# A change to a kernel

A Trainium2 kernel in raw Bass. Each change is traced through the code before it is run; then its result is given, and at the end why.

## The inputs

From the reference program:

~~~python
D_MODEL = 1024
BATCH = 1
SEQ = 512
DEPTH = 1
FOURIER_GROUPS = 4
FOURIER_WIDTH = D_MODEL // 2
FOURIER_GROUP_DIM = FOURIER_WIDTH // FOURIER_GROUPS
MLA_HEADS = 8
QK_NOPE_DIM = 64
QK_ROPE_DIM = 32
V_HEAD_DIM = (D_MODEL // 2) // MLA_HEADS
Q_LORA_RANK = 384
KV_LORA_RANK = 256
Q_BLOCK = 128
ROPE_THETA = 10000.0
D_FF = 2816
NORM_EPS = 1e-6
N_ADA = 9
W_IN_COLS = FOURIER_WIDTH + Q_LORA_RANK + KV_LORA_RANK + QK_ROPE_DIM + 2 * D_MODEL
SPLIT_1 = FOURIER_WIDTH
SPLIT_2 = SPLIT_1 + Q_LORA_RANK
SPLIT_3 = SPLIT_2 + KV_LORA_RANK
SPLIT_4 = SPLIT_3 + QK_ROPE_DIM
HEAD_DIM = 64
NSA_HEADS = 8
NSA_KV = 2
DSA_HEADS = 8
IDX_HEADS = 4
IDX_DIM = 64
CMP_LEN = 32
CMP_STRIDE = 16
CMP_HIDDEN = 2 * HEAD_DIM
SLC_LEN = 64
SLC_TOPN = 16
WIN = 512
DSA_TOPK = 256
D_FF_2 = 4 * D_MODEL
D_MIX = (NSA_HEADS + DSA_HEADS) * HEAD_DIM
EPS = 1e-6
SLC_Q_BLOCK = 16
NEG = -1e30
NSA_COLS = [NSA_HEADS * HEAD_DIM] + [NSA_KV * HEAD_DIM] * 6 + [NSA_HEADS * 3]
D_IN = sum(IN_COLS)
def setup_inputs(seed=0):
    out = dict(first_inputs(seed))
    for name, value in second_inputs(seed + 1).items():
        if name != "x":
            out[name + "_2"] = value
    return out
def setup_inputs(seed=0):
    import zlib
    import numpy as np
    out = dict(_drawn_inputs(seed))
    spreads = {}
    factors = {'ada_b': 4.127,
     'ffn1_norm': 8.0,
     'mix_norm': 8.0,
     'q_norm': 8.0,
     'w_q_up': 8.0,
     'kv_norm': 8.0,
     'w_kv_up': 4.817,
     'w_mla_out': 4.517,
     'ffn2_norm': 8.0,
     'b_ada_2': 3.469,
     'g_pre_mix_2': 4.467,
     'g_post_mix_2': 8.0,
     'g_pre_ffn_2': 8.0,
     'g_post_ffn_2': 8.0,
     'cmp_pe_k_2': 8.0,
     'cmp_pe_v_2': 56.514,
     'cmp_w1_k_2': 3.105,
     'cmp_w2_k_2': 3.165}
    for name, (base, spread) in spreads.items():
        noise = np.random.default_rng([zlib.crc32(name.encode()), seed]).standard_normal(out[name].shape)
        drawn = base * np.exp(spread * noise) if base else spread * noise
        out[name] = __import__('jax').numpy.asarray(drawn.astype(out[name].dtype))
    for name, factor in factors.items():
        out[name] = (out[name] * factor).astype(out[name].dtype)
    return out
~~~

## The kernel

This version passes the check below. Parts that the changes do not touch are left out, as marked.

~~~python
from contextlib import ExitStack
import numpy as np
import concourse.bass as bass
from concourse import mybir
F32 = mybir.dt.float32
F32R = mybir.dt.float32r
I32 = mybir.dt.int32
ALU = mybir.AluOpType
ACT = mybir.ActivationFunctionType
AX = mybir.AxisListType.X
P = 128
D = 1024
T = 512
NC = D // P
NQ = T // P
HT = T // 2
# ... lines 17 to 20 left out
QK = NOPE + ROPE_1
NSA_HEADS, NSA_KV, HD = 8, 2, 64
# ... lines 23 to 30 left out
SLOT = 2048
# ... lines 32 to 34 left out
PT_SLOT = 3 * PT_ROW + 512
# ... lines 36 to 44 left out
FFN_TILES = 2 * sum(ITERS) + 16
W_FFN1 = 0
W_MIX = W_FFN1 + FFN_TILES
# ... lines 48 to 54 left out
W_OUT = W_MLA + 2
W_FFN2 = W_OUT + 4
# ... lines 57 to 67 left out
ADA_START = len(START_STEPS)
# ... lines 69 to 74 left out
V_PE = 256
A_FFN1, A_MIX, A_FFN2, A_PREMIX, A_POSTMIX, A_PREFFN, A_POSTFFN, A_G1, A_G3 = range(0, 72, 8)
X_INIT, X_F1A, X_F1B, X_MIX, X_F2A, X_F2B, X_FINAL, X_ATT, X_END = range(0, 72, 8)
# ... lines 78 to 105 left out
def build(nc, a, out):
    ctx = ExitStack()
    base = -(-nc.sbuf_base // 512) * 512
    used = [base]
    def place(name, shape, dt=F32, at=None):
        n = 4 * int(np.prod(shape[1:]))
        if at is None:
            at = used[0]
            used[0] += -(-n // 32) * 32
        return nc.alloc_sbuf_tensor_at(name, shape, dt, offset=at)
    def sem(name):
        return ctx.enter_context(nc.semaphore(name))
    raw = place("raw", [P, 2, SLOT])
    w_hi = place("w_hi", [P, 2, SLOT], F32R)
    w_lo = place("w_lo", [P, 2, SLOT], F32R)
    xT = place("xT", [P, NC, T])
    h_hi = place("h_hi", [P, NC, T], F32R)
    h_lo = place("h_lo", [P, NC, T], F32R)
    tt = place("tt", [P, 2, T])
    sq = place("sq", [P, 2, T])
    rb = place("rb", [P, T])
    sq_sum = place("sq_sum", [P, T])
    std = place("std", [P, T])
    ones = place("ones", [P, P])
    kst = place("kst", [P, K_COLS])
    vec = place("vec", [P, 320])
    mod = place("mod", [P, 120])
    fac = place("fac", [P, 72])
    cT = place("cT", [P, 2, NC])
    xx = std[:, 2 * P:3 * P]
    warm = place("warm", [P, 1])
    tile_rows = vec[:, 121:122]
    x_sums = std[:, 3 * P:3 * P + NQ]
# ... lines 139 to 144 stand in the diff
    def at(kb):
        assert arena + kb * KB <= end, kb
        return int(arena + kb * KB)
# ... lines 148 to 151 left out
    g_hi = place("g_hi", [P, 16, T], F32R, at=at(0))
    g_lo = place("g_lo", [P, 16, T], F32R, at=at(32))
    sg = place("sg", [P, 2, T], at=at(64))
# ... lines 155 to 160 stand in the diff
    lat = place("lat", [P, 5, T], at=at(36))
    kr_raw = place("kr_raw", [QK, T], at=at(86))
    sq_sum2 = place("sq_sum2", [P, T], at=at(88))
# ... lines 164 to 227 left out
    ps = ctx.enter_context(nc.psum_tensor("ps", [P, 8, 512], F32))
    B_ADA, B_NORM, B_NORM2 = 4, 5, 6
# ... lines 230 to 232 left out
    ROWS_Q = P // NQ
    SCALED_BANKS = {1: (6, 7), 2: (6, 7), 3: (2, 3), 4: (4, 7)}
    def scaled(i, m):
        return ps[:, SCALED_BANKS[i][m % 2]] if i else tt[:, m % 2]
    def norm_bank(i):
        return B_NORM2 if i == 5 else B_NORM
# ... lines 239 to 241 left out
    raw_in = [sem("raw_in0"), sem("raw_in1")]
    hi_done = sem("hi_done")
    split_done = sem("split_done")
    tile_used = sem("tile_used")
# ... lines 246 to 253 left out
    x_ready, y_ready = sem("x_ready"), sem("y_ready")
    n_tr = sem("norm_turned")
    n_sq, n_acc, n_sum, n_std, n_inv, n_rb = (sem(f"norm_{s}") for s in ("sq", "acc", "sum", "std", "inv", "rb"))
    l_sq, l_acc, l_sum, l_std, l_inv, l_rb = (sem(f"lat_{s}") for s in ("sq", "acc", "sum", "std", "inv", "rb"))
    h_t, h_hi_done, h_lo_done = sem("h_t"), sem("h_hi_done"), sem("h_lo_done")
# ... lines 259 to 264 stand in the diff
    q_ev = sem("q_ev")
    win_mm, win_hi, win_free = sem("win_mm"), sem("win_hi"), sem("win_free")
    u_half, u_folded, u_low = sem("u_half"), sem("u_folded"), sem("u_low")
# ... lines 268 to 275 left out
        sem(s) for s in ("gate_mm", "gate_done", "yb_mm", "yb_read", "yb_sum", "yb_hi", "yb_lo"))
# ... lines 277 to 287 left out
    wo2_mm = sem("wo2_mm")
    ident = kst[:, K_ID:K_ID + P]
# ... lines 290 to 296 stand in the diff
        return ON_DVE * (i - 1 - (i > N_PREFFN)) + m + 1
    def last_added(i):
        return added(i - 1 if i == N_PREFFN else i, ON_DVE - 1)
# ... lines 300 to 304 left out
    def tile_plan():
# ... lines 306 to 330 left out
        def parts(*names):
            loads, c = [], 0
            for name, n in names:
                first = I2[name] if isinstance(name, str) else I2[name[0]] + name[1]
# ... lines 335 to 352 left out
    arrived = {}
    for n in range(N_TILES):
        loads_before[n % 2] += len(plan[n][0]) if n in plan else 1
        arrived[n] = 16 * loads_before[n % 2]
# ... lines 357 to 368 left out
    def slot(t, n, kc, cols):
        room = t[:, n % 2] if t is raw else split_room(n)[t is w_lo]
        return room[:, 0:kc * cols].rearrange("p (k c) -> p k c", c=cols)
# ... lines 372 to 375 left out
        for iters in ITERS:
# ... lines 377 to 380 left out
    def signal(ins, s, i, per, tiles=1):
        ins.then_inc(tile_used, tiles) if i % per == per - 1 else ins.then_inc(s, 1)
    def wait_product(eng, s, i, per, n0, tiles=1, before=0):
# ... lines 384 to 393 left out
    def wait_rot2(eng, i):
        if ROT2[i][1]:
            eng.wait_ge(tile_used, ROT2[i][0] + 1)
        else:
            eng.wait_ge(rp_mm, 4 + sum(1 - last for _, last in ROT2[:i + 1]))
    @block.sync
    def _(sp):
        sp.dma_start(kst[:, 0:P], a["kst"][:, 0:P]).then_inc(id_in, 16)
        x_rows = a["x"].rearrange("o (c p) d -> p (o c) d", p=P)
        for c in range(NQ):
            sp.dma_start(x_nat[:, c], x_rows[:, c]).then_inc(x_in[c], 16)
# ... lines 405 to 407 left out
        def load_ada(s):
            w, c = ada_rows(s)
            if s < ADA_START + 2:
                sp.wait_ge(row_summed, (1, 4)[s - ADA_START])
            else:
                sp.wait_ge(ada_summed, s - 1 - ROWS)
            sp.dma_start(ada[:, s % 2], w[:, :, c:c + 256]).then_inc(ada_in[s % 2], 16)
# ... lines 415 to 420 stand in the diff
            if not first:
                sp.wait_ge(split_done, n0 + 2 * i + u - 1)
            src = w[:, :, bass.ds((i + it0) * 256, 256)]
            sp.dma_start(slot(raw, n0 + u, NC, 256), src).then_inc(raw_in[(n0 + u) % 2], 16)
        def load_down(n0, w, k0, kc, j, u):
            n = n0 + 2 * j + u
            sp.wait_ge(split_done, n - 1)
            sp.dma_start(slot(raw, n, kc, 256), w[:, k0 + u * kc:k0 + u * kc + kc, 256 * j:256 * j + 256]).then_inc(raw_in[n % 2], 16)
        for i in range(2):
            halves, gate_w, up_w, down_w = ffn_tiles(i)
            for half, (n0, it0, iters) in enumerate(halves):
                i0 = 0
                s0 = (ADA_START, ADA_START + 16, 38, 50)[2 * i + half]
                if n0 == 0:
                    load_gu(0, 0, gate_w, 0, 0, first=True)
                    for q, s in enumerate(START_STEPS):
                        w, c = ada_rows(s)
                        if q == 7:
                            sp.wait_ge(row_summed, 1)
                        sp.dma_start(start_ada(q), w[:, :, c:c + 256]).then_inc(start_in[q], 16)
                        if q == 1:
                            load_gu(0, 0, up_w, 0, 1, first=True)
                    load_gu(0, 1, gate_w, 0, 0)
                    load_ada(s0)
                    load_ada(s0 + 1)
                    sp.dma_start(kst[:, P:K_COLS], a["kst"][:, P:K_COLS]).then_inc(kst_in, 16)
                    load_gu(0, 1, up_w, 0, 1)
# ... lines 448 to 454 stand in the diff
                        s = s0 + u
# ... lines 456 to 461 stand in the diff
                        load_down(n0 + 2 * iters, down_w, 2 * it0, kc, j, u)
                    if i == 0 and j % 2 == 0:
                        for u in range(2):
                            load_ada(s0 + 2 * iters + j + u)
            if i == 0:
                for n in range(W_MIX, W_FFN2):
                    load_tile(n)
            else:
                for n in range(W_IN2, W_FFN3):
                    load_tile(n)
                    if n == W_CMP[0]:
                        for j, name in enumerate(("cmp_w2_k_2", "cmp_w2_k_2", "cmp_w2_v_2")):
                            sp.wait_ge(split_done, n)
                            sp.dma_start(w2sb[:, j, :], a[name].rearrange("o p d -> p (o d)")).then_inc(w2_in, 16)
        up_w, down_w = w2d(a["w_up_2"]), w2d(a["w_down_2"])
        for half in range(2):
# ... lines 478 to 531 left out
    def turned(t):
        first = PT_SLOT * (2 * (t // 8 % 2) + t % 2)
# ... lines 534 to 541 left out
    def _(pool):
# ... lines 543 to 604 left out
        scaled = [0]
# ... lines 606 to 622 left out
        for half in range(2):
# ... lines 624 to 632 left out
    def _(pe):
# ... lines 634 to 637 left out
        def group(o, n, kc, cols, c0, m, xh, xl, k0=0, start=True, stop=True, middle=None):
            wh, wl = slot(w_hi, n, kc, cols), slot(w_lo, n, kc, cols)
# ... lines 640 to 645 left out
        def pair_of_groups(banks, n, h_ready, first_done=None, high_first=False, middle=None):
            wh, wl = slot(w_hi, n, NC, 256), slot(w_lo, n, NC, 256)
            for k in range(NC):
                if middle is not None and k == NC // 2:
                    middle()
                if high_first:
                    pe.wait_ge(h_hi_done, h_ready + k + 1)
                    for m in range(2):
                        c = slice(P * m, P * m + P)
                        pe.matmul(ps[:, banks[m]], wh[:, k, c], h_hi[:, k], start=k == 0, stop=False)
                        pe.matmul(ps[:, banks[m]], wl[:, k, c], h_hi[:, k], start=False, stop=False)
                pe.wait_ge(h_lo_done, h_ready + k + 1)
                for m in range(2):
                    c = slice(P * m, P * m + P)
                    if high_first:
                        last = pe.matmul(ps[:, banks[m]], wh[:, k, c], h_lo[:, k], start=False, stop=k == NC - 1)
                    else:
                        last = mm3(ps[:, banks[m]], wh[:, k, c], wl[:, k, c], h_hi[:, k], h_lo[:, k], k == 0, k == NC - 1)
                    if first_done is not None and k == NC - 1 and m == 0:
                        last.then_inc(first_done, 1)
            return last
# ... lines 667 to 680 left out
        def norm_sum(i):
            if i:
                pe.wait_ge(n_std, i)
            bank, plain = norm_bank(i), ones[:, 0:ROWS_Q]
            pe.wait_ge(n_acc, last_added(i))
            quarter_sums(bank, sq_sum2 if i == N_FINAL_PRE else sq_sum, plain, True, False)
            for m in range(ON_DVE, NC):
                if m == NC - 1 and i in IDLE_NORMS:
                    idle_products(4, 0)
                pe.wait_ge(n_sq, squared(i, m))
                weight = gain2[:, m:m + 1].broadcast_to([P, ROWS_Q]) if i == N_FINAL_PRE else plain
                last = quarter_sums(bank, sq[:, m % 2], weight, False, m == NC - 1)
            last.then_inc(n_sum, 1)
        def columns_spread(bank):
            for c in range(NQ):
                last = pe.matmul(ps[:, bank, P * c:P * c + P], rb[:, c:c + 1].broadcast_to([P, P]), ident,
                                 start=True, stop=True)
            return last
        def norm_turn(i):
            pe.wait_ge(n_std, i + 1)
            pe.transpose(ps[:, norm_bank(i), P:2 * P], std[:, 0:P], ident).then_inc(n_tr, 1)
        def norm_spread(i):
            if i == N_POSTMIX:
                pe.wait_ge(n_inv, i + 1)
                spread(norm_bank(i), rb[:, 0:P]).then_inc(n_rb, 1)
            else:
                if i in IDLE_NORMS:
                    idle_products(2, 0)
                norm_turn(i)
                if i in IDLE_NORMS:
                    idle_products(2, 0)
                pe.wait_ge(n_inv, i + 1)
                columns_spread(norm_bank(i)).then_inc(n_rb, 1)
                if i in IDLE_NORMS:
                    idle_products(7, 0)
        def final_sum():
            quarter_sums(B_NORM2, sq_sum, ones[:, 0:ROWS_Q], True, False)
            for m in range(ON_DVE, NC):
                last = quarter_sums(B_NORM2, sq[:, m % 2], ones[:, 0:ROWS_Q], False, m == NC - 1)
            last.then_inc(f_sum, 1)
# ... lines 721 to 726 stand in the diff
                pe.wait_ge(ada_rows_ev, i + (s - ADA_START) // 2)
            for q in range(NQ):
                last = pe.matmul(ps[ROWS_Q * q:ROWS_Q * q + ROWS_Q, B_ADA, 0:P], ones[:, 0:ROWS_Q],
                                 ada_sum[:, q // 2, P * (q % 2):P * (q % 2) + P], start=True, stop=True)
            last.then_inc(ada_mm, 2)
        pe.wait_ge(id_in, 16)
        for i in range(2 * NQ):
# ... lines 734 to 736 left out
            if i >= 4:
                pe.wait_ge(x_ready, X_INIT + i - 3)
# ... lines 739 to 776 left out
        def first_products(u, k):
            wh, wl = slot(w_hi, u, NC, 256), slot(w_lo, u, NC, 256)
# ... lines 779 to 813 left out
        def gate_up(i, half, it):
            f = ffn[i]
            n0, it0, iters = ffn_tiles(i)[0][half]
            x0 = ((X_F1A, X_F1B), (X_F2A, X_F2B))[i][half]
            s0 = (ADA_START, ADA_START + 16, 38, 50)[2 * i + half]
            for u in range(2):
                pe.wait_ge(split_done, it * 2 + (n0 + u + 1))
# ... lines 821 to 827 stand in the diff
            halves = ffn_tiles(i)[0]
            for half, (n0, it0, iters) in enumerate(halves):
                s0 = (ADA_START, ADA_START + 16, 38, 50)[2 * i + half]
                x0 = ((X_F1A, X_F1B), (X_F2A, X_F2B))[i][half]
                first = i == 0 and half == 0
                if first:
                    pe.wait_ge(split_done, 3)
                    pe.wait_ge(f["silu"], 2 + START)
                    pair_of_groups((0, 1), 2, 0).then_inc(tile_used, 1)
                    pe.wait_ge(mod_read, 4)
                    ada_pair(s0)
                    pe.wait_ge(split_done, 4)
                    pe.wait_ge(f["hid"], 2 + START)
                    pair_of_groups((2, 3), 3, 0).then_inc(tile_used, 1)
                    pe.wait_ge(split_done, 5)
                    pe.wait_ge(f["silu"], 4 + START)
                    pair_of_groups((0, 1), 4, 0, middle=lambda: ada_pair(s0 + 2)).then_inc(tile_used, 1)
                    pe.wait_ge(split_done, 6)
# ... lines 846 to 852 stand in the diff
                with pe.Fori(0, 2) as jj:
                    for jo in range(2):
                        pe.wait_ge(x_ready, jj * 4 + (x0 + 2 * jo - 2))
                        for u in range(2):
                            if i == 0 and jo == 1 and u == 1:
                                ada_pair(s0 + 2 * iters, jj)
                            n = n1 + 2 * jo + u
                            pe.wait_ge(split_done, jj * 4 + (n + 1))
                            pe.wait_ge(f["hid"], 2 * it0 + iters * (u + 1) + START)
                            for m in range(2):
                                last = group(ps[:, 2 * jo + m], n, iters, 256, P * m, P, g_hi, g_lo,
                                             k0=iters * u, start=u == 0, stop=u == 1)
                                if u == 1 and m == 0:
# ... lines 866 to 873 stand in the diff
            return group(ps[0:m, g % 4], n, kc, cols, c0, m, xh, xl)
        g = 0
        for j, outs in enumerate((((0, P), (P, P)), ((0, P), (P, P)), ((0, P), (64, QK)), ((0, P), (P, P)), ((0, P), (P, P)))):
# ... lines 877 to 884 stand in the diff
                    for i, (b, s) in enumerate(((B_NORM, sq_sum), (B_NORM2, sq_sum2))):
                        pe.wait_ge(l_acc, (3, 5)[i])
                        quarter_sums(b, s, ones[:, 0:ROWS_Q], True, True).then_inc(l_sum, 1)
                if g == 9:
                    pe.wait_ge(l_inv, 1)
                    spread(B_NORM, rb[:, 2 * P:3 * P])
                    spread(B_NORM2, rb[:, 3 * P:4 * P]).then_inc(l_rb, 1)
# ... lines 892 to 895 left out
        pe.wait_ge(split_done, n + 1)
        ch, cl = slot(w_hi, n, 1, 256)[:, 0], slot(w_lo, n, 1, 256)[:, 0]
        def along_d(gr):
            pe.wait_ge(win_free, g + gr - 3)
# ... lines 900 to 924 left out
        for j in range(2):
            n = W_FO + j
            pe.wait_ge(split_done, n + 1)
            wh, wl = slot(w_hi, n, 4, 512), slot(w_lo, n, 4, 512)
# ... lines 929 to 1034 left out
        for i in range(8):
            n = W_MLA + i // 4
            if i % 4 == 0:
                pe.wait_ge(split_done, n + 1)
            pe.wait_ge(gate_done, 13 + i) if i < 4 else pe.wait_ge(yb_read, i - 3)
            signal(group(ps[:, i % 4], n, 4, 512, P * (i % 4), P, o_hi, o_lo), yb_mm, i, 4)
        pe.wait_ge(split_done, W_OUT + 1)
        pe.wait_ge(yb_read, 6)
        wh, wl = slot(w_hi, W_OUT, NC, 256), slot(w_lo, W_OUT, NC, 256)
        for k in range(NC):
            pe.wait_ge(yb_lo, k + 1)
            for i in range(2):
                c = slice(P * i, P * i + P)
                last = mm3(ps[:, i], wh[:, k, c], wl[:, k, c], h_hi[:, k], h_lo[:, k], k == 0, k == NC - 1)
                if k == NC - 1:
                    signal(last, wo_mm, i, 2)
        for i in range(2, 8):
            n = W_OUT + i // 2
            if i % 2 == 0:
# ... lines 1054 to 1061 stand in the diff
        norm_spread(N_FINAL_PRE)
        r = [0]
        def proj(n, half, middle=None):
            i = ROT1 + r[0]
            if r[0] == 2:
                pe.wait_ge(n_std, N_FINAL_PRE + 1)
# ... lines 1068 to 1073 left out
        def next_tile(n):
            pe.wait_ge(split_done, n + 1)
# ... lines 1076 to 1078 left out
        signal(pair_of_groups((1, 0), n, 24, rp_mm, high_first=True), rp_mm, 1, 2)
# ... lines 1080 to 1124 left out
        def compress(j):
# ... lines 1126 to 1128 left out
            wh, wl = slot(w_hi, n, 16, P), slot(w_lo, n, 16, P)
# ... lines 1130 to 1236 left out
        plain = ones[:, 0:ROWS_Q]
# ... lines 1238 to 1257 left out
        def four_groups(n, h_ready):
            def products(k, u):
                wh, wl = slot(w_hi, n + u, NC, 256), slot(w_lo, n + u, NC, 256)
# ... lines 1261 to 1279 left out
        for half in range(2):
# ... lines 1281 to 1333 left out
    def norm_squares(act, i, ready, first, src, chunks=range(NC)):
        for m in chunks:
            act.wait_ge(ready, first + m + 1)
            if m >= 2:
                act.wait_ge(n_acc, added(i, m - 2))
            elif i > 1:
                act.wait_ge(n_acc, last_added(i - 1))
            act.activation(sq[:, m % 2], src[:, m], ACT.Square).then_inc(n_sq, 1)
    def norm_root(act, i):
        act.wait_ge(n_sum, i + 1)
        if i:
# ... lines 1345 to 1353 stand in the diff
        def rows(v, lo, n, r, c=0):
            src = v.rearrange("o (m p) -> (o m) p", p=P) if len(v.shape) == 2 else v.rearrange("(m p) -> m p", p=P)
# ... lines 1356 to 1368 left out
        act.activation(cT[:, 0, :], cT[:, 0, :], ACT.Silu).then_inc(c_ready, 1)
# ... lines 1370 to 1376 left out
        act.activation(std[:, 0:NQ], x_sums, ACT.Sqrt, scale=1.0 / D, bias=eps[:, 0:1]).then_inc(n_std, 1)
        for pair in range(4):
# ... lines 1379 to 1381 left out
            act.copy(ada_sum[:], ps[:, 7].rearrange("p (a b) -> p a b", a=2)).then_inc(row_ready, 1)
            mod_high(act, 0, 0, chunks=(2 * pair, 2 * pair + 1))
        def ada_columns(s, i=0):
            act.wait_ge(ada_mm, i * 2 + (s + 2))
            act.wait_ge(mod_in, i * (16 * NQ) + (MOD_START + 8 * NQ * (s - ADA_START)))
            act.copy(ada_rows, ps[:, B_ADA, 0:P]).then_inc(ada_rows_ev, 1)
            act.wait_ge(ada_rows_ev, i + ((s - ADA_START) // 2 + 1))
            for q in range(NQ):
                c = 2 * s + q
                dst = mod[:, c:c + 1] if isinstance(i, int) else mod[:, bass.ds(i * 4 + c, 1)]
                act.dma_start(dst, ada_rows[ROWS_Q * q:ROWS_Q * q + 1, :]).then_inc(mod_in, 16)
        def run_ffn(i):
# ... lines 1394 to 1400 stand in the diff
                        act.activation(sg[:, m], ps[:, m], ACT.Silu).then_inc(f["silu"], 1)
                    ada_columns(s0, it)
                if i == 0 and half == 0:
                    for v in range(2):
                        ada_columns(s0 + 2 * iters + 2 * v)
# ... lines 1406 to 1414 stand in the diff
                root_table(act)
# ... lines 1416 to 1421 stand in the diff
            act.wait_ge(l_acc, j - 1) if j >= 2 else act.wait_ge(n_sum, 2)
            act.activation(sq[:, j % 2], lat[:, j], ACT.Square).then_inc(l_sq, 1)
        def fold_high(j):
            wait_product(act, win_mm, 6 + j, 2, W_MIX)
            act.copy(upper_u[:, j % 2], ps[:, (6 + j) % 4, HT:T]).then_inc(u_half, 1)
            act.wait_ge(u_folded, 2 * j + 2)
            act.wait_ge(win_free, 7 + j)
            act.copy(u_hi[:, j], tt[:, j % 2]).then_inc(win_hi, 1)
        def along_d_high(j):
            wait_product(act, win_mm, j, 4, W_DFT_D, before=5)
            act.copy(a_hi[:, j], ps[:, (10 + j) % 4]).then_inc(win_hi, 1)
        def along_s_high(j):
            wait_product(act, win_mm, j, 4, W_DFT_S, before=8)
            act.copy(u_hi[:, j], ps[:, (14 + j) % 4]).then_inc(win_hi, 1)
        def latent_high(j):
            act.wait_ge(l_t, j + 1)
            act.copy(ln_hi[:, j], tt[:, j % 2]).then_inc(l_hi_done, 1)
# ... lines 1439 to 1492 left out
        def exps(t):
# ... lines 1494 to 1496 left out
            act.activation(p1[:, (t + 3) % P1_SLOTS], ps[:, B_S[t % len(B_S)]], ACT.Exp, bias=small1[:, 8 + t % 8:9 + t % 8],
                           scale=QK ** -0.5, accum_out=small1[:, 16 + t % 16:17 + t % 16]).then_inc(at_exp, 1)
# ... lines 1499 to 1503 left out
        def out_high(pair):
            act.wait_ge(at_pv, 4 * pair + 4)
            act.copy(o_hi[:, pair], ps[:, B_O[pair % 2]]).then_inc(o_hi_done, 1)
# ... lines 1507 to 1510 left out
        act.wait_ge(tile_used, W_QUP + 2)
# ... lines 1512 to 1521 left out
            act.activation(gate[:, i], ps[:, i % 4], ACT.Sigmoid).then_inc(gate_done, 1)
        for i in range(8):
# ... lines 1524 to 1531 stand in the diff
        norm_root(act, N_FINAL_PRE)
        act.wait_ge(f_sum, 1)
        act.activation(std[:, P:2 * P], ps[:, B_NORM2, 0:P], ACT.Sqrt, scale=1.0 / D, bias=eps[:, 0:1]).then_inc(f_std, 1)
        mod_high(act, 3, 72)
        def raw_copy(i):
# ... lines 1537 to 1539 left out
            act.copy(rp_raw2[:, b], ps[:, raw_bank(i)]).then_inc(rp_raw, 1)
            for lo in (0, HD):
                first, second = slice(lo, lo + 32), slice(lo + 32, lo + HD)
# ... lines 1543 to 1548 left out
        act.copy(sq_sum[:], ps[:, B_NORM2]).then_inc(f_kept, 1)
# ... lines 1550 to 1574 left out
        def blocks_high(j):
# ... lines 1576 to 1581 left out
            for rows, odd in ((lower, 0), (upper, 1)):
                first = V_PE + 32 * j + odd
# ... lines 1584 to 1650 left out
        for half in range(2):
# ... lines 1652 to 1665 left out
    def _(dve):
        count = [0]
        def step(ins):
            count[0] = count[0] + 1
            ins.then_inc(dve_step, 1)
            dve.wait_ge(dve_step, count[0])
        def column(t, c):
            return t[:, c:c + 1]
# ... lines 1674 to 1683 left out
        def norm_add(i, m):
            dve.wait_ge(n_sq, squared(i, m))
            src = sq[:, m % 2]
            if m == 0:
                if i:
                    dve.wait_ge(n_sum, i)
                if i > 1:
                    dve.wait_ge(n_acc, last_added(i - 1))
                if i == N_FINAL_PRE:
                    step(dve.tensor_scalar(sq_sum2[:], src, column(gain2, 0), None, ALU.mult))
                dve.tensor_copy(sq_sum[:], src).then_inc(n_acc, 1)
            else:
                dve.wait_ge(n_acc, added(i, m - 1))
                if i == N_FINAL_PRE:
                    step(dve.scalar_tensor_tensor(sq_sum2[:], src, column(gain2, m), sq_sum2[:], ALU.mult, ALU.add))
                dve.tensor_tensor(sq_sum[:], sq_sum[:], src, ALU.add).then_inc(n_acc, 1)
        def norm_inverse(i):
            if i == N_POSTMIX:
                dve.wait_ge(n_std, i + 1)
                dve.reciprocal(rb[:, 0:P], std[:, 0:P]).then_inc(n_inv, 1)
            else:
                dve.wait_ge(n_tr, i - (i > N_POSTMIX))
                dve.reciprocal(rb[:, 0:NQ], ps[:, norm_bank(i), P:2 * P:ROWS_Q]).then_inc(n_inv, 1)
        def norm_of(i):
            dve.wait_ge(n_rb, i + 1)
            return ps[:, norm_bank(i)]
        def chunks_then_add(i, chunk):
            for m in range(NC):
# ... lines 1712 to 1717 stand in the diff
                if m is not None:
                    if m >= 2:
                        dve.wait_ge(h_lo_done, 8 * i + m - 1)
                    dve.scalar_tensor_tensor(scaled(i, m), xT[:, m], column(fac, factor + m), inverse,
                                             ALU.mult, ALU.mult).then_inc(h_t, 1)
                if m != chunks[0]:
# ... lines 1724 to 1729 stand in the diff
            step(dve.tensor_scalar(running, w[:, 0], cT[:, c, 0:1], None, ALU.mult))
            for j in range(1, NC):
                ins = dve.scalar_tensor_tensor(dst if j == NC - 1 else running, w[:, j], cT[:, c, j:j + 1], running,
                                               ALU.mult, ALU.add)
                if j < NC - 1:
                    step(ins)
            ins.then_inc(ada_summed, 1)
        def ada_step(s, i=0, per=0):
            b = s % 2
            dve.wait_ge(ada_in[b], i * (8 * per) + 16 * ((s - ADA_START) // 2 + 1))
            dve.wait_ge(ada_mm, i * per + (s - 1))
            weighted_sum(ada_sum[:, b], ps[:, B_RUN, 256 * b:256 * b + 256], ada[:, b], 0 if s < ADA_1 else 1)
        def copy_x(m):
            dve.wait_ge(x_tr, m + 1)
            c, h = divmod(m, 2)
            dve.tensor_copy(xT[:, 4 * h:4 * h + 4, P * c:P * c + P],
                            ps[:, m % 4].rearrange("p (m t) -> p m t", t=P)).then_inc(x_ready, 1)
# ... lines 1747 to 1749 left out
        for lo, hi in ((0, 109), (128, 208), (256, 320)):
            ins = dve.tensor_copy(vec[:, lo:hi], ps[:, B_NORM2, lo:hi])
# ... lines 1752 to 1776 left out
        def add_product(bank, m, factor):
            dve.scalar_tensor_tensor(xT[:, m], ps[:, bank], column(fac, factor + m), xT[:, m],
                                     ALU.mult, ALU.add).then_inc(x_ready, 1)
        def block2_factors():
# ... lines 1781 to 1783 left out
            for dst, g, v in ((A_POSTMIX, 72 + 16, V_POSTMIX), (A_POSTFFN, 72 + 40, V_POSTFFN)):
                step(dve.tensor_tensor(fac[:, dst:dst + 8], mod[:, g:g + 8], vec[:, v:v + 8], ALU.mult))
            step(dve.tensor_tensor(fac[:, A_PREMIX:A_PREMIX + 8], fac[:, A_PREMIX:A_PREMIX + 8], vec[:, V_FINAL:V_FINAL + 8], ALU.mult))
        def run_ffn(i):
            f = ffn[i]
            for half, (n0, it0, iters) in enumerate(ffn_tiles(i)[0]):
# ... lines 1790 to 1799 stand in the diff
                        dve.wait_ge(f["silu"], it * 2 + (2 * it0 + m + 1 + START))
                        dve.wait_ge(tile_used, it * 2 + (n0 + 2))
                        k = 2 * it + m
                        dve.wait_ge(f["hid"], it * 2 + (2 * it0 + m + START))
                        step(dve.tensor_tensor(tt[:, m], sg[:, m], ps[:, 2 + m], ALU.mult))
# ... lines 1805 to 1810 stand in the diff
                    step(dve.tensor_scalar(fac[:, A_G1:A_G1 + 8], mod[:, 16:24], 0.5, None, ALU.mult))
# ... lines 1812 to 1818 stand in the diff
                            block2_factors()
                        if m == 2:
                            angles_turns(1, pos2[:])
# ... lines 1822 to 1825 left out
                    if i == 0 and m % 4 == 0:
                        for u in range(2):
                            ada_step(s0 + 2 * iters + m // 2 + u)
                    if m % 2:
                        dve.wait_ge(tile_used, n1 + 2 * (m // 2) + 2)
                    else:
                        dve.wait_ge(down_first, 4 * (2 * i + half) + m // 2 + 1)
                    add_product(m % 4, m, (A_G1, A_G3)[i])
                if half == 0:
# ... lines 1835 to 1842 stand in the diff
        norm_inverse(1)
        dve.wait_ge(ada_summed, ADA_STEPS_1 - ROWS)
        modulated(1, A_MIX, 24)
        read_mod(40, 72, V_ADA1 + 40, ADA_STEPS_1)
        read_mod(72, 2 * ADA_STEPS_1, V_ADA2, ADA_STEPS_1)
        gained(A_FFN2, 56, V_FFN2)
# ... lines 1849 to 1855 stand in the diff
            dve.wait_ge(l_sq, j + 1)
            s = sq_sum if j < 3 else sq_sum2
            if j in (0, 3):
                dve.wait_ge(n_sum, 2)
                dve.tensor_copy(s[:], sq[:, j % 2]).then_inc(l_acc, 1)
            else:
                dve.wait_ge(l_acc, j)
                dve.tensor_tensor(s[:], s[:], sq[:, j % 2], ALU.add).then_inc(l_acc, 1)
        def fold(j):
            f, u = tt[:, j % 2], ps[:, (6 + j) % 4]
            dve.wait_ge(u_half, j + 1)
            first, mirrored = u[:, 1:HT], upper_u[:, j % 2, HT - 1:0:-1]
            dve.tensor_tensor(f[:, 1:HT], first, mirrored, ALU.add).then_inc(u_folded, 1)
            dve.tensor_tensor(f[:, HT + 1:T], first, mirrored, ALU.subtract).then_inc(u_folded, 1)
            dve.tensor_copy(f[:, 0:T:HT], u[:, 0:T:HT]).then_inc(win_free, 1)
            dve.wait_ge(win_hi, j + 1)
            dve.tensor_tensor(u_lo[:, j], tt[:, j % 2], u_hi[:, j].bitcast(F32), ALU.subtract).then_inc(u_low, 1)
# ... lines 1873 to 2006 left out
        for m in range(NC + 1):
            if m < NC:
# ... lines 2009 to 2014 left out
                dve.tensor_tensor(tt[:, m % 2], gate[:, m], ya[:, m], ALU.add).then_inc(yb_sum, 1)
            if m >= 1:
# ... lines 2017 to 2019 left out
                dve.tensor_tensor(h_lo[:, k], tt[:, k % 2], h_hi[:, k].bitcast(F32), ALU.subtract).then_inc(yb_lo, 1)
        def mix_out(m):
# ... lines 2022 to 2028 stand in the diff
        norm_inverse(N_FINAL_PRE)
        modulated(3, A_PREMIX, 72)
# ... lines 2031 to 2043 left out
        def final_norm(m):
            dve.scalar_tensor_tensor(xT[:, m], xT[:, m], column(vec, V_FINAL + m), sq_sum[:],
                                     ALU.mult, ALU.mult).then_inc(x_ready, 1)
# ... lines 2047 to 2134 left out
        def cmp_scores(b):
# ... lines 2136 to 2138 left out
            for gr in range(2):
                ins = dve.tensor_tensor(s.rearrange("p (q g h n) -> p q g h n", q=2, g=2, n=32)[:, :, gr],
# ... lines 2141 to 2224 left out
        def add_normed(factor, first, inverse):
            def chunk(m):
                if m:
                    dve.wait_ge(x_ready, first + m)
                step(dve.scalar_tensor_tensor(tt[:, m % 2], y2[:, m], column(fac, factor + m), inverse, ALU.mult, ALU.mult))
                dve.tensor_tensor(xT[:, m], xT[:, m], tt[:, m % 2], ALU.add).then_inc(x_ready, 1)
# ... lines 2231 to 2268 left out
        for half in range(2):
# ... lines 2270 to 2284 left out
            def down(m):
# ... lines 2286 to 2326 left out
~~~

## The check

Each version is built for the chip and then run in the instruction-level simulator with its race detector on. The run must end, and the outputs must be finite and agree with the reference within bounds. A version can fail by a data race, a semaphore race, a deadlock, NaN or inf, wrong values, a read of memory that it has not written, or a refusal by the build. The simulator fills memory that was never written with NaN and refuses most reads of bytes that still belong to an earlier tile.

## Change 1, to the kernel above

~~~diff
--- before.py
+++ after.py
@@ -139,6 +139,8 @@
     ada_rows = rb[:, 2 * P:3 * P]
     eps, free, tiny = vec[:, 110:112], vec[:, 112:120], vec[:, 120:121]
     gain2, postmix2 = vec[:, 208:216], vec[:, 216:224]
+    shift_out = {1: vec[:, 224:226], 2: vec[:, 226:228]}
+    shift_sum = tt[:, 0, 0:256]
     arena = -(-used[0] // 512) * 512
     end = nc.sbuf_usable_end
     KB = 1024
@@ -155,6 +157,8 @@
     ada = place("ada", [P, 2, NC, 256], at=at(68))
     ada_sum = place("ada_sum", [P, 2, 256], at=at(84))
     ada_more = place("ada_more", [P, 5, NC, 256], at=at(24))
+    z_hi2 = place("z_hi2", [P, NC, T], F32R, at=at(0))
+    z_lo2 = place("z_lo2", [P, NC, T], F32R, at=at(48))
     ya = place("ya", [P, NC, T], at=at(0))
     ln_hi = place("ln_hi", [P, 5, T], F32R, at=at(16))
     ln_lo = place("ln_lo", [P, 5, T], F32R, at=at(26))
@@ -259,6 +263,8 @@
     xf_done, ff_done, cross_sum = (sem(f"second_{s}") for s in ("xf", "ff", "sums"))
     f_sum, f_std, f_inv, f_rb, f_kept = (sem(f"final_{s}") for s in ("sum", "std", "inv", "rb", "kept"))
     down_first = sem("down_first")
+    z_hi_done, z_lo_done, z_used, z_scaled, z_kept = (sem(f"plain_{s}") for s in ("high", "low", "used", "scaled", "kept"))
+    shift_summed, shift_mm = sem("shift_summed"), sem("shift_mm")
     l_t, l_hi_done, l_lo_done = sem("l_t"), sem("l_hi_done"), sem("l_lo_done")
     ffn = [{s: sem(f"ffn{i}_{s}") for s in ("silu", "hid")} for i in (1, 2)]
     f3 = {s: sem(f"ffn3_{s}") for s in ("relu", "sq", "hid")}
@@ -290,7 +296,8 @@
     N_FINAL_PRE = 3
     N_POSTMIX, N_PREFFN = 4, 5
     ON_DVE = NC - 2
-    IDLE_NORMS = (1, 2, N_FINAL_PRE)
+    IDLE_NORMS = (N_FINAL_PRE,)
+    PLAIN = {1: (W_MIX, A_MIX, 24, h_hi, h_lo), 2: (W_FFN2, A_FFN2, 48, z_hi2, z_lo2)}
     def squared(i, m):
         return NC * (i - 1 - (i > N_PREFFN)) + m + 1
     def added(i, m):
@@ -415,6 +422,8 @@
         def load_tile(n):
             loads, kc, cols = plan[n]
             sp.wait_ge(split_done, n - 1)
+            if n == W_MIX + 2:
+                sp.wait_ge(shift_summed, 1)
             for src, c0, m, p0, k0 in loads:
                 sp.dma_start(slot(raw, n, kc, cols)[p0:p0 + src.shape[0], k0:k0 + src.shape[1], c0:c0 + m], src).then_inc(raw_in[n % 2], 16)
         def load_gu(n0, i, w, it0, u, first=False):
@@ -448,7 +457,7 @@
                     load_ada(s0 + 2)
                     load_ada(s0 + 3)
                     i0 = 2
-                with sp.Fori(i0, iters) as it:
+                def load_step(it):
                     for u, w in enumerate((gate_w, up_w)):
                         load_gu(n0, it, w, it0, u)
                     for u in range(2):
@@ -456,6 +465,12 @@
                         w, c = ada_rows(s)
                         sp.wait_ge(ada_summed, it * 2 + (s - 1 - ROWS))
                         sp.dma_start(ada[:, s % 2], w[:, :, bass.ds(it * 512 + c, 256)]).then_inc(ada_in[s % 2], 16)
+                if n0 == W_FFN2:
+                    load_step(0)
+                    sp.wait_ge(shift_summed, 2)
+                    i0 = 1
+                with sp.Fori(i0, iters) as it:
+                    load_step(it)
                 kc = iters
                 for j in range(4):
                     for u in range(2):
@@ -721,6 +736,36 @@
         def final_spread():
             pe.wait_ge(f_inv, 1)
             spread(B_NORM2, rb[:, P:2 * P]).then_inc(f_rb, 1)
+        def plain_tile(i, banks, first_done=None):
+            n, _, _, zh, zl = PLAIN[i]
+            wh, wl = slot(w_hi, n, NC, 256), slot(w_lo, n, NC, 256)
+            for k in range(NC):
+                if k == 2:
+                    pe.wait_ge(shift_summed, i)
+                    for m in range(2):
+                        last = pe.matmul(ps[:, norm_bank(i), 2 * P + m:2 * P + m + 1], shift_sum[:, P * m:P * m + P], ones[:, 0:1],
+                                         start=True, stop=True)
+                    last.then_inc(shift_mm, 1)
+                    norm_sum(i)
+                elif k == 3:
+                    norm_turn(i)
+                elif k == 4:
+                    pe.wait_ge(n_inv, i + 1)
+                    columns_spread(norm_bank(i)).then_inc(n_rb, 1)
+                pe.wait_ge(z_hi_done, 8 * (i - 1) + k + 1)
+                for m in range(2):
+                    c = slice(P * m, P * m + P)
+                    pe.matmul(ps[:, banks[m]], wh[:, k, c], zh[:, k], start=k == 0, stop=False)
+                    pe.matmul(ps[:, banks[m]], wl[:, k, c], zh[:, k], start=False, stop=False)
+                pe.wait_ge(z_lo_done, 8 * (i - 1) + k + 1)
+                for m in range(2):
+                    c = slice(P * m, P * m + P)
+                    last = pe.matmul(ps[:, banks[m]], wh[:, k, c], zl[:, k], start=False, stop=k == NC - 1)
+                    if k == NC - 1 and m == 0 and first_done is not None:
+                        last.then_inc(first_done, 1)
+                if i == 1 and k < NC - 1:
+                    last.then_inc(z_used, 1)
+            last.then_inc(tile_used, 1)
         def ada_pair(s, i=0):
             pe.wait_ge(ada_summed, i * 2 + (s + 2 - ROWS))
             if s > ADA_START or not isinstance(i, int):
@@ -821,7 +866,7 @@
                 pe.wait_ge((f["silu"], f["hid"])[u], it * 2 + (2 * it0 + START))
                 if half:
                     pe.wait_ge(x_ready, x0 - 2 + 2 * u)
-                pair_of_groups((2 * u, 2 * u + 1), n0 + u, (0, 16)[i], high_first=u == 0 and half == 0 and i == 1).then_inc(tile_used, 1)
+                pair_of_groups((2 * u, 2 * u + 1), n0 + u, (0, 16)[i]).then_inc(tile_used, 1)
             ada_pair(s0, it)
         def run_ffn(i):
             f = ffn[i]
@@ -846,7 +891,14 @@
                     pe.wait_ge(f["hid"], 4 + START)
                     pair_of_groups((2, 3), 5, 0).then_inc(tile_used, 1)
                     ada_pair(s0 + 4)
-                with pe.Fori(3 if first else 0, iters) as it:
+                plain = n0 == W_FFN2
+                if plain:
+                    pe.wait_ge(split_done, n0 + 1)
+                    plain_tile(2, (0, 1))
+                    pe.wait_ge(split_done, n0 + 2)
+                    pair_of_groups((2, 3), n0 + 1, 16, high_first=True).then_inc(tile_used, 1)
+                    ada_pair(s0)
+                with pe.Fori(3 if first else 1 if plain else 0, iters) as it:
                     gate_up(i, half, it)
                 pe.wait_ge(f["silu"], 2 * (it0 + iters) + START)
                 n1 = n0 + 2 * iters
@@ -866,8 +918,6 @@
                                     last.then_inc(down_first, 1)
                             last.then_inc(tile_used, 1)
         run_ffn(0)
-        norm_sum(1)
-        norm_spread(1)
         def win_group(g, n, kc, cols, c0, m, xh, xl):
             if g >= 4:
                 pe.wait_ge(win_free, g - 3)
@@ -877,8 +927,11 @@
             n = W_MIX + j
             pe.wait_ge(split_done, n + 1)
             if j == 0:
-                signal(pair_of_groups((0, 1), n, 8, win_mm, high_first=True), win_mm, 1, 2)
-                g = 2
+                plain_tile(1, (0, 1), win_mm)
+                continue
+            if j == 1:
+                signal(pair_of_groups((2, 3), n, 8, win_mm, high_first=True), win_mm, 3, 2)
+                g = 4
                 continue
             for c0, m in outs:
                 if g == 8:
@@ -1054,8 +1107,6 @@
                 pe.wait_ge(split_done, n + 1)
             pe.wait_ge(yb_read, 5 + i) if i < 4 else pe.wait_ge(x_ready, X_MIX + i - 3)
             signal(group(ps[:, i % 4], n, NC, 256, P * (i % 2), P, h_hi, h_lo), wo_mm, i, 2)
-        norm_sum(2)
-        norm_spread(2)
         run_ffn(1)
         norm_sum(N_FINAL_PRE)
         final_sum()
@@ -1345,9 +1396,21 @@
             act.wait_ge(n_rb, i)
         act.activation(std[:, 0:P], ms[:] if i == N_PREFFN else ps[:, norm_bank(i), 0:P], ACT.Sqrt, scale=1.0 / D,
                        bias=(tiny if i == N_FINAL_PRE else eps)[:, 0:1]).then_inc(n_std, 1)
+    def plain_high(act, i, ready, first, chunks=range(NC)):
+        _, factor, _, zh, _ = PLAIN[i]
+        for m in chunks:
+            act.wait_ge(ready, first + m + 1)
+            act.activation(zh[:, m], xT[:, m], ACT.Identity, scale=fac[:, factor + m:factor + m + 1]).then_inc(z_hi_done, 1)
+    def keep_inverse(act, i):
+        act.wait_ge(n_rb, i + 1)
+        act.copy(sq_sum[:], ps[:, norm_bank(i)]).then_inc(z_kept, 1)
+    def wait_plain_used(eng, m):
+        eng.wait_ge(z_used, m + 1) if m < NC - 1 else eng.wait_ge(tile_used, W_MIX + 1)
     def mod_high(act, i, shift, chunks=range(NC)):
         for m in chunks:
             act.wait_ge(h_t, 8 * i + m + 1)
+            if i == 1:
+                wait_plain_used(act, m)
             act.activation(h_hi[:, m], scaled(i, m), ACT.Identity, bias=mod[:, shift + m:shift + m + 1]).then_inc(h_hi_done, 1)
     @block.scalar
     def _(act):
@@ -1394,7 +1457,13 @@
             f = ffn[i]
             for half, (n0, it0, iters) in enumerate(ffn_tiles(i)[0]):
                 s0 = (ADA_START, ADA_START + 16, 38, 50)[2 * i + half]
-                with act.Fori(0, iters) as it:
+                plain = n0 == W_FFN2
+                if plain:
+                    for m in range(2):
+                        act.wait_ge(z_scaled, m + 1)
+                        act.activation(sg[:, m], ps[:, m], ACT.Silu, bias=shift_out[2][:, m:m + 1]).then_inc(f["silu"], 1)
+                    ada_columns(s0)
+                with act.Fori(1 if plain else 0, iters) as it:
                     for m in range(2):
                         act.wait_ge(tile_used, it * 2 + (n0 + 1))
                         act.wait_ge(f["hid"], it * 2 + (2 * it0 + START))
@@ -1406,9 +1475,11 @@
             if i == 0:
                 root_table(act)
                 for v in range(2):
-                    norm_squares(act, 1, x_ready, X_F1B, xT, chunks=range(4 * v, 4 * v + 2))
-                    ada_columns(s0 + 2 * iters + 2 * v)
-                    norm_squares(act, 1, x_ready, X_F1B, xT, chunks=range(4 * v + 2, 4 * v + 4))
+                    for m in range(4 * v, 4 * v + 4):
+                        if m % 4 == 2:
+                            ada_columns(s0 + 2 * iters + 2 * v)
+                        norm_squares(act, 1, x_ready, X_F1B, xT, chunks=(m,))
+                        plain_high(act, 1, x_ready, X_F1B, chunks=(m,))
             else:
                 norm_squares(act, 3, x_ready, X_F2B, xT, chunks=range(4))
                 sines(tab2, 1)
@@ -1416,6 +1487,7 @@
                 norm_squares(act, 3, x_ready, X_F2B, xT, chunks=range(4, NC))
         run_ffn(0)
         norm_root(act, 1)
+        keep_inverse(act, 1)
         mod_high(act, 1, 24)
         for j in range(5):
             act.wait_ge(win_free, j + 1)
@@ -1524,8 +1596,11 @@
             act.wait_ge(yb_sum, i + 1)
             act.copy(h_hi[:, i], tt[:, i % 2]).then_inc(yb_hi, 1)
         root_table(act)
-        norm_squares(act, 2, x_ready, X_MIX, xT)
+        for m in range(NC):
+            norm_squares(act, 2, x_ready, X_MIX, xT, chunks=(m,))
+            plain_high(act, 2, x_ready, X_MIX, chunks=(m,))
         norm_root(act, 2)
+        keep_inverse(act, 2)
         mod_high(act, 2, 48)
         act.dma_start(pos2[:], a["positions_2"].broadcast_to([P, T])).then_inc(pos_in, 16)
         run_ffn(1)
@@ -1712,6 +1787,36 @@
                 chunk(m)
                 if m < ON_DVE:
                     norm_add(i, m)
+        def plain_low(i, m):
+            _, factor, _, zh, zl = PLAIN[i]
+            dve.wait_ge(z_hi_done, 8 * (i - 1) + m + 1)
+            dve.scalar_tensor_tensor(zl[:, m], xT[:, m], column(fac, factor + m), zh[:, m].bitcast(F32),
+                                     ALU.mult, ALU.subtract).then_inc(z_lo_done, 1)
+        def shift_sums(i):
+            n, _, shift, _, _ = PLAIN[i]
+            dve.wait_ge(raw_in[n % 2], arrived[n])
+            w = raw[:, n % 2].rearrange("p (k c) -> p k c", c=256)
+            step(dve.tensor_scalar(shift_sum, w[:, 0], column(mod, shift), None, ALU.mult))
+            for k in range(1, NC):
+                ins = dve.scalar_tensor_tensor(shift_sum, w[:, k], column(mod, shift + k), shift_sum, ALU.mult, ALU.add)
+                if k < NC - 1:
+                    step(ins)
+            ins.then_inc(shift_summed, 1)
+        def kept_inverse(i):
+            dve.wait_ge(z_kept, i)
+            return sq_sum[:]
+        def plain_chunks(i, chunk):
+            for m in range(NC):
+                chunk(m)
+                if m < ON_DVE:
+                    norm_add(i, m)
+                if m:
+                    plain_low(i, m - 1)
+                if m == ON_DVE - 1:
+                    shift_sums(i)
+            plain_low(i, NC - 1)
+            dve.wait_ge(shift_mm, i)
+            step(dve.tensor_copy(shift_out[i], ps[:, norm_bank(i), 2 * P:2 * P + 2]))
         def modulated(i, factor, shift, chunks=range(NC)):
             inverse = norm_of(i)
             for m in [*chunks, None]:
@@ -1724,6 +1829,8 @@
                     k = chunks[-1] if m is None else m - 1
                     dve.wait_ge(h_hi_done, 8 * i + k + 1)
                     dve.wait_ge(h_t, 8 * i + k + 1)
+                    if i == 1:
+                        wait_plain_used(dve, k)
                     dve.scalar_tensor_tensor(h_lo[:, k], scaled(i, k), column(mod, shift + k), h_hi[:, k].bitcast(F32),
                                              ALU.add, ALU.subtract).then_inc(h_lo_done, 1)
         def weighted_sum(dst, running, w, c):
@@ -1790,10 +1897,14 @@
                 s0 = (ADA_START, ADA_START + 16, 38, 50)[2 * i + half]
                 if i == 1 and half == 0:
                     dve.wait_ge(h_lo_done, 24)
+                plain = n0 == W_FFN2
+                if plain:
+                    dve.wait_ge(tile_used, n0 + 1)
+                    for m in range(2):
+                        dve.tensor_tensor(ps[:, m], ps[:, m], kept_inverse(2), ALU.mult).then_inc(z_scaled, 1)
                 start = count[0]
                 per = 14 + 4
-                with dve.Fori(0, iters) as it:
-                    count[0] = it * per + start
+                def hidden_step(it):
                     for u in range(2):
                         ada_step(s0 + u, it, 2)
                     for m in range(2):
@@ -1805,6 +1916,11 @@
                         step(dve.tensor_copy(g_hi[:, bass.ds(k, 1)], tt[:, m:m + 1]))
                         dve.tensor_tensor(g_lo[:, bass.ds(k, 1)], tt[:, m:m + 1], g_hi[:, bass.ds(k, 1)].bitcast(F32),
                                           ALU.subtract).then_inc(f["hid"], 1)
+                if plain:
+                    hidden_step(0)
+                with dve.Fori(1 if plain else 0, iters) as it:
+                    count[0] = it * per + start
+                    hidden_step(it)
                 count[0] = start + per * iters
                 if i == 0 and half == 0:
                     read_mod(16, 40, V_ADA1 + 16, ADA_START + 12)
@@ -1812,7 +1928,7 @@
                 x0 = ((X_F1A, X_F1B), (X_F2A, X_F2B))[i][half]
                 n1 = n0 + 2 * iters
                 def down(m):
-                    if i == 0 and half == 1 and m == 6:
+                    if i == 0 and half == 1 and m == 0:
                         gained(A_MIX, 32, V_MIX)
                     if i == 1 and half == 1:
                         if m == 0:
@@ -1835,8 +1951,10 @@
                     for m in range(NC):
                         down(m)
                     dve.wait_ge(x_ready, x0 + 8)
+                elif i == 0:
+                    plain_chunks(1, down)
                 else:
-                    chunks_then_add((1, 3)[i], down)
+                    chunks_then_add(3, down)
         step(dve.tensor_tensor(gain2[:], vec[:, V_FINAL:V_FINAL + 8], vec[:, V_FINAL:V_FINAL + 8], ALU.mult))
         step(dve.tensor_scalar(gain2[:], gain2[:], EPS, None, ALU.add))
         run_ffn(0)
@@ -1849,7 +1967,11 @@
         step(dve.tensor_scalar(fac[:, A_G3:A_G3 + 8], mod[:, 64:72], 0.5, None, ALU.mult))
         for j in range(5):
             wait_product(dve, win_mm, j, 2, W_MIX)
-            dve.tensor_copy(lat[:, j], ps[:, j % 4]).then_inc(win_free, 1)
+            if j < 2:
+                step(dve.tensor_tensor(ps[:, j], ps[:, j], kept_inverse(1), ALU.mult))
+                dve.tensor_scalar(lat[:, j], ps[:, j], shift_out[1][:, j:j + 1], None, ALU.add).then_inc(win_free, 1)
+            else:
+                dve.tensor_copy(lat[:, j], ps[:, j % 4]).then_inc(win_free, 1)
         wait_product(dve, win_mm, 5, 2, W_MIX)
         dve.tensor_copy(kr_raw[:], ps[0:QK, 1]).then_inc(win_free, 1)
         for j in range(5):
@@ -2022,7 +2144,7 @@
             wait_product(dve, wo_mm, m, 2, W_OUT)
             dve.scalar_tensor_tensor(xT[:, m], ps[:, m % 4], column(mod, 40 + m), xT[:, m],
                                      ALU.mult, ALU.add).then_inc(x_ready, 1)
-        chunks_then_add(2, mix_out)
+        plain_chunks(2, mix_out)
         norm_inverse(2)
         modulated(2, A_FFN2, 48)
         run_ffn(1)
~~~

### Trace

1. The diff, hunk by hunk.
 - `shift_out` takes vec columns 224:228; `shift_sum` is tt[:, 0, 0:256].
 - `z_hi2` at arena 0 to 16 KB and `z_lo2` at 48 to 64 KB, F32R.
 - New semaphores: z_hi_done, z_lo_done, z_used, z_scaled, z_kept, shift_summed, shift_mm.
 - IDLE_NORMS loses 1 and 2; PLAIN maps 1 to (h_hi, h_lo) and 2 to (z_hi2, z_lo2).
 - SP: `load_tile(W_MIX + 2)` waits shift_summed 1; the W_FFN2 loop is peeled once with a wait on shift_summed 2.
 - PE: `plain_tile` uses banks 0, 1 and norm bank 5, weight tiles W_MIX and W_FFN2; peeled trip in run_ffn; `norm_sum`/`norm_spread` for 1 and 2 removed after the down and output products; W_MIX+1 goes through banks 2, 3.
 - ACT: `plain_high`, `keep_inverse` (bank 5 into sq_sum), a guard in `mod_high`, a peeled Silu with bias.
 - DVE: `plain_low`, `shift_sums`, `plain_chunks`, a guard in `modulated`, a peeled `hidden_step`, scaled products in banks 0 and 1, `gained(A_MIX...)` moved to m == 0.

2. Space and first writers. The z buffers are 8*512*4 = 16384 bytes each, inside the ranges of g_hi (0 to 32) and g_lo (32 to 64). vec is loaded in 0:109, 128:208 and 256:320, and 208:224 hold gain2 and postmix2, so 224:228 is free in the printed code. `step(dve.tensor_copy(shift_out[i], ...))` writes it. `ya` at 0 is last read by the DVE sums that feed yb, and x_ready X_MIX+1 comes later through wo_mm. That closes z_hi2. What else sits at 48 KB is left out.

3. Raw weights. Does a load overwrite raw before `shift_sums` reads it? For W_MIX the slot mate is W_MIX+2, and `sp.wait_ge(shift_summed, 1)` stands before its load. For W_FFN2 trip 0 loads n0 and n0+1, and `sp.wait_ge(shift_summed, 2)` precedes trip 1. Both close.

4. Factors. `gained(A_MIX, 32, V_MIX)` at m == 0 of half 1 needs mod 32:40; `read_mod(16, 40, ...)` ran in half 0, after its loop. The first plain_high waits x_ready X_F1B+1, issued after it. Closed.

5. Progress. PE k=0 needs z_hi_done 1 and z_lo_done 1: DVE gives `plain_low(1, 0)` after chunk 1. k=2 needs shift_summed 1, given at m=5, which of PE's work depends only on products issued earlier. norm_sum needs n_sq 8 and n_acc, from ACT and DVE without help from this tile. k=4 needs n_inv, after `norm_inverse(1)`, whose n_tr came from k=3. DVE waits shift_mm 1, incremented before norm_sum. No cycle appears.

6. h_hi reuse for norm 1. mod_high(1) overwrites chunk m that plain_tile reads: `eng.wait_ge(z_used, m + 1)`, and for m=7 tile_used W_MIX+1. The increments for k=0..6 sit on the zl matmul, last of the chunk, and matmuls complete in order. Closed.

7. sq_sum. keep_inverse writes it after n_rb, hence after norm_sum read it. lat j=0,1 read it after `wait_ge(z_kept, i)`, and the copy into s at j=0 of the latent loop follows on DVE after the stepped multiplies. Closed.

8. Banks 0 and 1 at the start of plain_tile(1). Who last read them? In half 1 the down products put chunks 4, 5, 6, 7 in banks 0, 1, 2, 3 at jj=1, and DVE reads them by `add_product(m % 4, m, ...)`, incrementing x_ready. PE waits in the down loop `pe.wait_ge(x_ready, jj * 4 + (x0 + 2 * jo - 2))`: jj=1, jo=0 gives x0+2, jo=1 gives x0+4. So after the last down tile PE knows only that adds 0 to 3 are done.
 Formerly `norm_sum(1)` followed: `pe.wait_ge(n_acc, last_added(i))` covers add 5, and n_sq up to 8 covers add 7. The diff removes that call from this place and moves it inside plain_tile at k == 2.

9. Does another wait order add 4 before the `start=k == 0` matmul on bank 0? In order: split_done W_MIX+1; z_hi_done 1, from ACT after x_ready X_F1B+1 (add 0); z_lo_done 1, from DVE after chunk 1. None reaches add 4. ada_pair at jj=1 waits ada_summed for the two steps of m=4, but in `down(4)` those steps come before `add_product(4, ...)`, so they order nothing about the read. SP loads W_MIX after `load_ada` waits that reach only the steps of m=0. The body that splits the tile is left out; the printed tile loads carry no x_ready wait.
 So DVE reading ps[:, 0] for chunk 4 and ps[:, 1] for chunk 5 against PE overwriting banks 0 and 1 has no ordering semaphore in the printed lines. The last down tile's products give time on a usual schedule, but time is no order.

10. The same for plain_tile(2). Output groups 4 to 7 land in banks 0 to 3; group i waits `x_ready, X_MIX + i - 3`, so i=7 gives X_MIX+4, i.e. chunks 0 to 3. Then the removed `norm_sum(2)` leaves split_done, z_hi_done 9 and z_lo_done 9. z_lo_done 9 is the low of chunk 0, issued after mix_out(1). mix_out(4) reading ps[:, 0] is again unordered with the start matmul.

11. Bank 5. The shift matmuls write columns 256 and 257 and increment shift_mm; PE then goes straight to `norm_sum(i)`, quarter sums into bank 5. DVE, after `wait_ge(shift_mm, i)`, reads `ps[:, norm_bank(i), 2 * P:2 * P + 2]`. Do those bytes survive? columns_spread overwrites them only after n_inv, which follows the stepped copy, and first_mm clears bits, not data. The values hold. Yet the read is unordered with PE writes to the same bank, and the Trainium skill's PSUM page says two engines in one bank and quadrant collide whatever the columns. ACT's norm_root read of bank 5 is unordered with it too.

12. Bank 5 again: after n_rb, keep_inverse on ACT and `modulated` on DVE both read it with no order between them. The same page counts reads against reads as collisions on hardware; whether the check reports that pair is open.

13. Peeled FFN2 trip. DVE scales banks 0 and 1 after tile_used n0+1, ACT waits z_scaled m+1, and the g_hi writes at 0 to 4 KB wait tile_used n0+2, after plain_tile read z_hi2. The next trip's bank 0 write waits silu 2, as before. The operands are one PSUM and one SBUF input, which is legal. Closed.

14. Weighing. Values and progress look sound: W^T(factor*x)*inverse + W^T shift is the same product. The first fault met is at plain_tile(1), k=0: the overwrite of banks 0 and 1 against the DVE adds of chunks 4 and 5, whose guard left with norm_sum(1). Next comes the shared bank 5 between norm_sum and the shift copy. Both are orderings absent from the printed code rather than certain wrong numbers, so the forecast is a data race report. The chance of a pass rests on a hidden ordering or a detector that judges by actual overlap.

Verdict before the run: it fails with a data race (chance of passing: 24 in 100).

### Result

The version failed with a data race.

~~~text
PsumBankConflict: PSUM bank conflict (core 0): PE WRITE(ps) and the earlier DVE READ(ps) both use PSUM bank 0, partitions 0-31, and nothing orders them: the earlier instruction is DVE instruction #384 and engine PE is only synchronized with DVE instructions through #383.
Prior Instruction I-10717 : DVE TensorScalarPtr wait:S[down_first]>=7 out=[dt.float32@xT_52_set+2048:[[4096, 128], [1, 512]]] in=[dt.float32@ps_set:[[4096, 128], [1, 512]], dt.float32@fac_64_set+60:[[72, 128], [1, 1]], dt.float32@xT_52_set+2048:[[4096, 128], [1, 512]]] op0=AluOpType.mult reverse0=False op1=AluOpType.add reverse1=False apply_transpose=False is_tensor_scalar_addr=False is_scalar_tensor_tensor=True is_tensor_tensor_scan=False negate_second_output=False  update:S[x_ready]++1
Current Instruction I-3085 :  PE Matmult wait:S[plain_high]>=1 out=[dt.float32@ps_set:[[4096, 128], [1, 512]]] in=[dt.float32r@h_hi_53_set:[[4096, 128], [1, 512]], dt.float32r@w_hi_50_set:[[4096, 128], [1, 128]]] start_tensor_calc=True stop_tensor_calc=False tile_size=(128, 128) tile_position=(0, 0) 
~~~

## Trying a fix

Steps 8 and 9: the PE `Matmult` waiting plain_high 1 starts bank 0; unordered DVE #384 is add 4 (`down_first` 7, fac+60), PE covering #383. A wait for add 5 covers banks 0, 1; steps 10 to 12 need the same, a later shift copy and ordered readers.

~~~diff
--- before.py
+++ after.py
@@ -738,4 +738,5 @@
             spread(B_NORM2, rb[:, P:2 * P]).then_inc(f_rb, 1)
         def plain_tile(i, banks, first_done=None):
+            pe.wait_ge(x_ready, (X_F1B, X_MIX)[i - 1] + 6)
             n, _, _, zh, zl = PLAIN[i]
             wh, wl = slot(w_hi, n, NC, 256), slot(w_lo, n, NC, 256)
@@ -1781,4 +1782,6 @@
                 dve.reciprocal(rb[:, 0:NQ], ps[:, norm_bank(i), P:2 * P:ROWS_Q]).then_inc(n_inv, 1)
         def norm_of(i):
+            if i in PLAIN:
+                dve.wait_ge(z_kept, i)
             dve.wait_ge(n_rb, i + 1)
             return ps[:, norm_bank(i)]
@@ -1817,4 +1820,5 @@
             plain_low(i, NC - 1)
             dve.wait_ge(shift_mm, i)
+            dve.wait_ge(n_tr, i)
             step(dve.tensor_copy(shift_out[i], ps[:, norm_bank(i), 2 * P:2 * P + 2]))
         def modulated(i, factor, shift, chunks=range(NC)):
~~~

`x_ready` plus 6 orders adds 4 and 5 before banks 0 and 1; both need only earlier products. After `n_tr`, PE leaves bank 5 alone until `n_inv`, so columns 256 and 257 are read safely. The `z_kept` wait puts ACT's copy before DVE's reads. No cycle appears, as `plain_low` of chunk 7 precedes the wait. The left-out tenants of arena 48 KB and `B_RUN` remain the main risk. Chance of passing: 77 in 100.

The patched version passed the check.

The run confirms that the patched version passes; it was not run on a chip. The `x_ready` wait cures the bank 0 fault. It gives up the overlap with adds 4 and 5, the readers of banks 0 and 1: chunk 0's products of `plain_tile` now start only after add 5. The `n_tr` and `z_kept` waits were not tested alone, so neither bank 5 fault is proven by a run. The forecast's risk about arena 48 KB and `B_RUN` rests on left-out lines.

## Why change 1 failed

The deciding rule is in the message and in the PSUM page of the Trainium skill: PSUM is guarded by bank and quadrant, so the last reader of a bank and quadrant must be ordered before another engine's write there. Before the change, `norm_sum(1)` and `norm_sum(2)` stood ahead of the next tile, and their `n_acc` and `n_sq` waits covered the adds. On a chip the overwrite could destroy unread products, or collide with the read, whenever DVE lags; not run there.

The trace in hindsight. The cause was found before the run. Steps 8 and 9 decided it.

One detail in step 9 is false. Its list of waits "before the `start=k == 0` matmul" includes z_lo_done 1, but that wait stands after the wh and wl matmuls on zh, so of the two only z_hi_done 1 precedes. Step 10 repeats this with z_lo_done 9; of the two only z_hi_done 9 precedes. The conclusion of both holds.

The failing run stopped at bank 0 in `plain_tile(1)`, so step 10 and the bank 5 pairs of steps 11 and 12 were not reached. The patched version orders them all at once, and its pass does not show which of those pairs the check would have reported. Steps 2 and 9 touched left-out lines.

To carry over. When a reduction is moved from between two tiles into the middle of the next, list the waits it carried and check that, for each PSUM bank and quadrant, the last reader on another engine is still waited for before the next matmul that writes there.
